# A change to a kernel

A Trainium2 kernel in Tile. Each change is traced through the code before it is run; then its result is given, and at the end why.

## The inputs

From the reference program:

~~~python
D_MODEL = 1024
BATCH = 1
SEQ = 512
DEPTH = 1
N_META = 16
GRID_W = 64
Q_BLOCK = 128
HEAD_DIM = 64
ROPE_THETA = 10000.0
EPS = 1e-6
A_HEADS = 8
A_KV_HEADS = 2
A_GROUP = A_HEADS // A_KV_HEADS
A_WIDTH = A_HEADS * HEAD_DIM
A_KV_WIDTH = A_KV_HEADS * HEAD_DIM
B_HEADS = 4
B_VDIM = 2 * HEAD_DIM
B_WIDTH = B_HEADS * B_VDIM
MIX_WIDTH = A_WIDTH + B_WIDTH
IN_WIDTH = A_WIDTH + 2 * A_KV_WIDTH + 3 * B_WIDTH
D_FF = -(-8 * D_MODEL // (3 * 256)) * 256
MLA_HEADS = 8
MLA_Q_RANK = 384
MLA_KV_RANK = 256
MLA_NOPE_DIM = 64
MLA_ROPE_DIM = 32
MLA_V_DIM = 64
MLA_QK_DIM = MLA_NOPE_DIM + MLA_ROPE_DIM
FOX_HEADS = 8
FOX_HEAD_DIM = 64
FOX_WIDTH = FOX_HEADS * FOX_HEAD_DIM
MIX_WIDTH_2 = MLA_HEADS * MLA_V_DIM + FOX_WIDTH
BLOCK_Q = 128
IN_SPLITS = (MLA_Q_RANK, MLA_KV_RANK, MLA_ROPE_DIM, FOX_WIDTH, FOX_WIDTH, FOX_WIDTH, FOX_HEADS)
IN_WIDTH_2 = sum(IN_SPLITS)
PEER_HEADS = 8
N_KEYS = 128
N_EXPERTS = N_KEYS * N_KEYS
PEER_QDIM = 256
PEER_HALF = PEER_QDIM // 2
def setup_inputs(seed=0):
    out = dict(first_inputs(seed))
    for name, value in second_inputs(seed + 1).items():
        if name != "x":
            out[name + "_2"] = value
    return out
def setup_inputs(seed=0):
    import zlib
    import numpy as np
    out = dict(_drawn_inputs(seed))
    spreads = {}
    factors = {'a_q_norm_g': 8.0,
     'a_k_norm_g': 8.0,
     'b_lambda_k1': 8.0,
     'b_lambda_q2': 8.0,
     'b_ada_2': 7.54,
     'norm1_g_2': 8.0,
     'mla_qa_g_2': 8.0,
     'mla_kva_g_2': 8.0,
     'w_uq_2': 2.899,
     'mla_q_g_2': 8.0,
     'mla_k_g_2': 8.0,
     'fox_q_g_2': 8.0,
     'fox_k_g_2': 8.0,
     'norm2_g_2': 8.0}
    for name, (base, spread) in spreads.items():
        noise = np.random.default_rng([zlib.crc32(name.encode()), seed]).standard_normal(out[name].shape)
        drawn = base * np.exp(spread * noise) if base else spread * noise
        out[name] = __import__('jax').numpy.asarray(drawn.astype(out[name].dtype))
    for name, factor in factors.items():
        out[name] = (out[name] * factor).astype(out[name].dtype)
    return out
~~~

## The kernel

This version passes the check below. Parts that the changes do not touch are left out, as marked.

~~~python
import math
from contextlib import ExitStack, contextmanager
import numpy as np
import concourse.bass as bass
import concourse.tile as tile
from concourse import mybir
F32 = mybir.dt.float32
F32R = mybir.dt.float32r
BF16 = mybir.dt.bfloat16
I32 = mybir.dt.int32
U32 = mybir.dt.uint32
AF = mybir.ActivationFunctionType
OP = mybir.AluOpType
AX = mybir.AxisListType
PSUM = bass.MemoryType.PSUM
DRAM = bass.MemoryType.DRAM
P = 128
NTOK = 512
NMETA = 16
# ... lines 20 to 25 stand in the diff
EARLY = 24
NS = 128
TD = NTOK - NS
NROW = 6
# ... lines 30 to 41 left out
_VECS = ["ga", "gf", "g1", "g2", "bada", "gqa", "gkva", "gsub", "foxq", "foxk", "mlaq", "mlak", "bf"]
_VW = {"ga": 8, "gf": 8, "g1": 8, "g2": 8, "bada": 48, "gqa": 3, "gkva": 2, "gsub": 1, "foxq": 1, "foxk": 1,
# ... lines 44 to 54 left out
def _arrays(i):
# ... lines 56 to 62 left out
    def heads(w, lo, n):
# ... lines 64 to 66 left out
    parts = [np.concatenate([ka, va], 1), qa]
# ... lines 68 to 84 left out
    parts = []
# ... lines 86 to 117 left out
    th = np.float32(10000.0)
# ... lines 119 to 133 left out
class Stream:
# ... lines 135 to 138 left out
        self.tiles, self.parts = {}, {}
        self.nraw, self.extra = 2, None
        self.left = {}
    def add(self, ap, widths, act=None, slow=0):
        first = len(self.pieces)
# ... lines 144 to 171 left out
    def pump(self, n=99):
        nc = self.nc
        self.load()
        while n > 0 and self.split < len(self.pieces):
            j = self.split
            e, off, w, act, slow = self.pieces[j]
            if sum(p[3] is None for p in self.pieces[self.freed:j]) >= self.depth or e >= self.loaded:
                break
            src = self.tiles[e][:, off:off + w]
            if act is not None:
                act(src)
                self.parts[j] = None
            else:
                hi = self.ring.tile([P, 1024], F32R, tag="wh", name="wh")
                lo = self.ring.tile([P, 1024], F32R, tag="wl", name="wl")
                nc.scalar.copy(out=hi[:, :w], in_=src)
                (nc.gpsimd if slow else nc.vector).tensor_tensor(out=lo[:, :w], in0=src, in1=hi[:, :w].bitcast(F32),
                                                                 op=OP.subtract)
                self.parts[j] = (hi, lo)
            self.left[e] -= 1
            self.split += 1
            n -= 1
            self.load()
    def get(self, j):
        while self.split <= j:
            before = self.split
            self.pump(1)
            assert self.split > before, (j, self.split, self.freed)
        return self.parts[j]
    def free(self, j):
        self.freed = max(self.freed, j)
        while self.freed < len(self.pieces) and self.pieces[self.freed][3] is not None and self.freed < self.split:
            self.freed += 1
def _merge(main, filler):
    free = 0.0
# ... lines 207 to 213 left out
    for _ in filler:
# ... lines 215 to 221 left out
def _run(gen):
    while True:
        try:
            next(gen)
        except StopIteration as e:
            return e.value
class Program:
# ... lines 229 to 246 left out
    def part(self, name):
        with self.tc.tile_pool(name="ph" + name, bufs=1) as self.ph:
            yield
    @contextmanager
    def banks(self, name, single, double=0):
        with ExitStack() as ctx:
            ent = lambda **k: ctx.enter_context(self.tc.tile_pool(space=PSUM, **k))
            self.psb = ent(name="psb" + name, bufs=single)
            if double:
                self.pss = ent(name="pss" + name, bufs=double)
            yield
    def slot(self, shape, dt=F32, name="m"):
        return self.mp.tile(shape, dt, tag="m", name=name)
    def pt(self, shape, dt=F32, name="pt"):
        return self.ptp.tile(shape, dt, tag="pt", name=name)
    def tmp(self, shape, dt=F32, name="p"):
        return self.pp.tile(shape, dt, tag="p", name=name)
# ... lines 264 to 267 left out
    def bank(self, shape=(P, 512), name="b"):
        return self.psb.tile(list(shape), F32, tag="b", name=name)
    def bank2(self, name="s2"):
        return self.pss.tile([P, 2, 512], F32, tag="s2", name=name)
# ... lines 272 to 286 left out
    def require(self, U, t):
        spare = self.spare
        while U.get("ready", 0) <= t:
            assert self.fill(), "the filler waits for what waits for it"
        self.spare = max(self.spare, min(spare, 0.0))
    def mm3(self, out, a, b, start, stop):
        mm = self.nc.tensor.matmul
        mm(out=out, lhsT=a[0], rhs=b[0], start=start, stop=False)
        mm(out=out, lhsT=a[0], rhs=b[1], start=False, stop=False)
        mm(out=out, lhsT=a[1], rhs=b[0], start=False, stop=stop)
# ... lines 297 to 299 left out
    def constants(self):
        nc, cp, d = self.nc, self.cp, self.d
        self.ident = cp.tile([P, P], F32, name="ident")
        self.identb = cp.tile([P, P], BF16, name="identb")
        self.maskb = cp.tile([P, P], BF16, name="maskb")
        self.ones = cp.tile([P, P], F32, name="ones")
        self.mhalf = cp.tile([P, 8], F32, name="mhalf")
        nc.vector.memset(self.ones, 1.0)
# ... lines 308 to 316 left out
        self.vt = cp.tile([P, nv], F32, name="vecs")
        nc.scalar.dma_start(out=self.vt, in_=d["vecs"])
        self.v, o = {}, 0
        for n in _VECS:
            self.v[n] = self.vt[:, o:o + _VW[n]]
            o += _VW[n]
        self.mod = cp.tile([P, 48], F32, name="mod")
# ... lines 324 to 336 stand in the diff
        self.rsqrt(r, v, n)
        return r
    def diag(self, r, n):
        dg = self.tmp([P, n * P], name="dg")
        self.nc.vector.tensor_tensor(out=dg.rearrange("p (i q) -> p i q", i=n),
                                     in0=self.ident.unsqueeze(1).to_broadcast([P, n, P]),
                                     in1=r[:, 0:n].unsqueeze(2).to_broadcast([P, n, P]), op=OP.mult)
        return dg
    def spread(self, r, n, ps):
        self.nc.tensor.matmul(out=ps[:, :n * P], lhsT=self.ones, rhs=self.diag(r, n), start=True, stop=True)
    def program(self):
        nc, d = self.nc, self.d
        self.st = st = Stream(nc, self.rawp, self.ringp, 5)
        ch = lambda name: [d[name][i] for i in range(d[name].shape[0])]
        two = [1024, 1024]
        self.pc = pc = {}
        pc["in"] = [st.add(a, two, slow=SLOW[0] if i > 2 else 0) for i, a in enumerate(ch("w_in"))][0]
        xts = [self.slot([P, 4, NKEY], name=f"xt{i}") for i in range(2)]
        self.constants()
        first = st.reserve(0)
        for i in range(2):
            s = slice(1024 * i, 1024 * i + 1024)
            nc.sync.dma_start(out=first[:, s], in_=d["w_in"][0][:, s])
            for j in range(0, 4, 2):
                nc.sync.dma_start(out=xts[i][:, j:j + 2],
                                  in_=d["xt"][i].rearrange("p (k t) -> p k t", k=4)[:, j:j + 2])
        pc["out"] = [st.add(a, two, slow=SLOW[1]) for a in ch("w_out")][0]
        gu, dn, ada = ch("w_gu"), ch("w_dn"), ch("w_ada")
        pc["gu"], pc["dn"] = {}, {}
        self.n_ada = 0
        na = 0
        for h in range(2):
            for f in range(FH):
                pc["gu"][h * FH + f] = st.add(gu[h * FH + f], two)
# ... lines 371 to 373 left out
            parts = [dn[5][:, 1024:2048]] * h + dn[6 * h:5 + 6 * h] + [dn[5][:, 0:1024]] * (1 - h)
            pc["dn"][h] = []
            for a in parts:
                j = st.add(a, two[:a.shape[1] // 1024])
                pc["dn"][h] += range(j, j + a.shape[1] // 1024)
# ... lines 379 to 382 left out
        pc["in2a"] = [st.add(a, two) for a in ch("w_in2a")][0]
        pc["in2f"] = [st.add(a, two, slow=SLOW[2]) for a in ch("w_in2f")][0]
        pc["mla"] = [st.add(a, [576, 512], slow=SLOW[3]) for a in ch("w_mla")]
        pc["o"] = [st.add(a, two, slow=SLOW[4]) for a in ch("w_o")][0]
        pc["pq"] = [st.add(a, two, slow=2) for a in ch("w_pq")][0]
        pu, pv = ch("pu"), ch("pv")
        pc["u"], pc["w"] = {}, {}
        for g in range(EARLY):
            pc["u"][g] = st.add(pu[g], two, slow=1)
# ... lines 392 to 396 left out
            early, late = early[2:], late[n:]
        for i, g in enumerate(self.order):
            n = self.order[i + 1] if i < 63 else 0
# ... lines 400 to 419 stand in the diff
    def x(self, k):
        return self.xr[k // 4][:, k % 4, :]
    def block1(self, xts):
        nc, st, d = self.nc, self.st, self.d
        ga = self.v["ga"]
        self.ah = [self.slot([P, 4, NKEY], F32R, name="ah") for _ in range(2)]
        self.al = [self.slot([P, 4, NKEY], F32R, name="al") for _ in range(2)]
# ... lines 427 to 430 left out
        xrow = [self.pt([P, 1024], name="xrow") for _ in range(5)]
# ... lines 432 to 434 left out
        for i in range(2):
            st.pump(1)
            for k in range(4 * i, 4 * i + 4):
                x = xts[i][:, k % 4, :]
                h, l = self.ah[i][:, k % 4, :], self.al[i][:, k % 4, :]
                nc.scalar.activation(out=h, in_=x, func=AF.Copy, scale=ga[:, k:k + 1])
                nc.vector.scalar_tensor_tensor(out=l, in0=x, scalar=ga[:, k:k + 1], in1=h.bitcast(F32),
                                               op0=OP.mult, op1=OP.subtract)
        self.tab = self.rotary_tables(*loads, self.slot)
        self.rs1 = self.ph.tile([P, 5], F32, name="rs1")
        self.rs1q = self.ph.tile([P, 5], F32, name="rs1q")
        nc.vector.memset(self.rs1, 1.0)
        s1, v = self.small(5), self.small(5)
        for i in range(5):
# ... lines 449 to 452 left out
            else:
                nc.scalar.activation(out=xrow[i][:n], in_=xrow[i][:n], func=AF.Square, accum_out=s1[:n, i:i + 1])
        for n, c in ((P, slice(0, 4)), (NMETA, slice(4, 5))):
# ... lines 456 to 460 left out
        A, B = {"nh": 8, "dv": 64}, [{"nh": 4, "dv": 128} for _ in range(2)]
        self.late = []
        self.mixed = {}
# ... lines 464 to 467 left out
        def filler():
# ... lines 469 to 472 left out
            st.pump()
            self.xr = [self.slot([P, 4, NTOK], name=f"xr{i}") for i in range(2)]
# ... lines 475 to 477 left out
            yield from self.since(32 + LAST1)
            yield from self.out_part(self.pc["out"], range(0, 4))
        self.filler = filler()
# ... lines 481 to 492 stand in the diff
            for j in range(2):
                self.mixed[k + 2 * i + j] = t[:, 0, j], t[:, 1, j]
    def lam(self, lv):
# ... lines 496 to 504 left out
        self.nlam = self.ph.tile([P, 1], F32, name="nlam")
        nc.vector.scalar_tensor_tensor(out=self.nlam, in0=e[:, 1:2], scalar=-lam0, in1=e[:, 0:1],
                                       op0=OP.add, op1=OP.subtract)
        self.gsub = self.ph.tile([P, 1], F32, name="gsubs")
# ... lines 509 to 517 left out
    def rotary_tables(self, tr, gn, new):
        nc = self.nc
        tab = new([P, 2, 2, 4, 64], name="tab")
        meta = self.ph.tile([NMETA, 1, 2, 1, 64], F32, tag="tabm", bufs=2, name="tabm")
        for n, t, tiles, qks in ((P, tab, slice(0, 4), range(2)), (NMETA, meta, slice(4, 5), range(1, 2))):
            m = tiles.stop - tiles.start
            for j, qk in enumerate(qks):
                for h in range(2):
                    g = gn[:n, qk, 32 * h:32 * h + 32].unsqueeze(1).to_broadcast([n, m, 32])
                    g2 = gn[:n, qk, 32 - 32 * h:64 - 32 * h].unsqueeze(1).to_broadcast([n, m, 32])
# ... lines 528 to 553 left out
    def products(self, ps, tok, n, first, width, per, last=False):
        st = self.st
        for k in range(8):
            hi, lo = st.get(first + k // per)
# ... lines 558 to 564 left out
    def head_sq(self, src, n, nh, w):
        nc = self.nc
        sq = self.tmp([P, nh, w], name="hsq")
# ... lines 568 to 579 left out
    def transposed(self, blocks, n, dst, tok, scale=None, rows=P):
        nc = self.nc
        nb = len(blocks)
        ps = self.bank((P, nb, P), name="tps")
# ... lines 584 to 586 left out
    def evac(self, hi, lo, ps, scale=None):
# ... lines 588 to 595 left out
    def proj1(self, U, unit, then={}):
        nc, st = self.nc, self.st
        first = self.pc["in"] + (0, 6, 12)[unit]
# ... lines 599 to 602 left out
        width = kw + dv
        per = 1024 // width
# ... lines 605 to 620 left out
        def keys(i, ps):
            n = P if i < 4 else NMETA
            ks = ps[:n, 0:kw].rearrange("p (h f) -> p h f", h=nk)
# ... lines 624 to 672 left out
    def tend(self, us):
        for e in self.late:
            e[0] += us
            if e[1][0][0] <= e[0]:
                e[1].pop(0)[1]()
        self.late = [e for e in self.late if e[1]]
        return us
# ... lines 680 to 693 left out
        ps = self.bank((P, 4, P), name="tp")
# ... lines 695 to 699 left out
        nc.scalar.copy(out=pt, in_=ps)
    def turn_back(self, os, k, t, scale=None):
        ps = self.bank((P, P), name="ot")
        self.nc.tensor.transpose(out=ps, in_=os, identity=self.ident)
        hi, lo = self.mixed[k]
        self.evac(hi[:, t * P:t * P + P], lo[:, t * P:t * P + P], ps, scale)
    def attend1(self, A, B):
# ... lines 707 to 710 left out
        at = [{} for _ in todo]
# ... lines 712 to 750 left out
        def values(i):
# ... lines 752 to 762 left out
            if u is None and k == 0:
                return
            e["os"] = os = self.ph.tile([P, P], F32, tag="os", bufs=4, name="os")
            if u is None:
# ... lines 767 to 770 left out
            else:
                nc.scalar.activation(out=os, in_=o, func=AF.Copy, scale=e["r"][:, 0:1])
                sq, e["ss"] = self.tmp([P, P], name="osq"), self.small(1)
                nc.scalar.activation(out=sq, in_=os, func=AF.Square, accum_out=e["ss"])
        def norm(i):
            if todo[i][3] is None:
                return
            e = at[i]
            v, r = self.small(1), self.small(1)
            nc.vector.tensor_scalar(out=v, in0=e["ss"], scalar1=1.0 / 128, scalar2=EPS, op0=OP.mult, op1=OP.add)
            self.rsqrt(r, v, 1)
            e["r"] = r
        def normed(i):
            if todo[i][3] is None:
                return
            e = at[i]
            nc.vector.tensor_scalar(out=e["os"], in0=e["os"], scalar1=e["r"], scalar2=None, op0=OP.mult)
        def back(i):
            U, t, h, u = todo[i]
            if u is None:
                if h % 2:
                    if h // 2 not in self.mixed:
                        self.mix_tiles(0, 2)
                    self.turn_back(at[i].pop("os"), h // 2, t)
            else:
                k = 4 + 2 * u + h
                if k not in self.mixed:
                    self.mix_tiles(4 + 2 * u)
# ... lines 799 to 822 stand in the diff
            nc.vector.scalar_tensor_tensor(out=x, in0=ps, scalar=gate[:, k:k + 1], in1=x, op0=OP.mult, op1=OP.add)
    def split_x(self, k, g):
        nc = self.nc
        h, l = self.ah[k // 4][:, k % 4, :], self.al[k // 4][:, k % 4, :]
# ... lines 827 to 859 stand in the diff
        if j == 0:
            self.cb = self.pt([P, 1024], name="cb")
            nc.scalar.activation(out=self.cb, in_=self.cr, func=AF.Silu)
            self.junk = self.pt([P, 1024], name="junk")
        self.n_ada += 1
        junk = self.junk
        nc.vector.scalar_tensor_tensor(out=junk, in0=src, scalar=1.0, in1=self.cb, op0=OP.mult, op1=OP.mult,
                                       accum_out=self.mod[:, j:j + 1])
        if j == 47:
# ... lines 869 to 874 stand in the diff
        nc.gpsimd.dma_start(out=self.cr, in_=bass.AP(tensor=a.tensor, offset=a.offset, ap=[[0, P], [1, 1024]]))
        for half in range(2):
            th = [self.slot([P, 4, NTOK], F32R, name="th") for _ in range(2)]
            tl = [self.slot([P, 4, NTOK], F32R, name="tl") for _ in range(2)]
            eh = [self.pt([P, 2, NTOK], F32R, name="eh") for _ in range(2)]
            el = [self.pt([P, 2, NTOK], F32R, name="el") for _ in range(2)]
            def part(a, e, f):
                return a[f // 4][:, f % 4] if f < 8 else e[(f - 8) // 2][:, (f - 8) % 2]
            def products(ps, j, k):
                hi, lo = st.get(j)
                s = slice(k * P, k * P + P)
                self.mm3(ps, (hi[:, s], lo[:, s]), (self.ah[k // 4][:, k % 4, :], self.al[k // 4][:, k % 4, :]),
                         k == 0, k == 7)
            def gated(f, pss):
                a = self.tmp([P, NTOK], name="gr")
                nc.vector.tensor_tensor(out=a, in0=pss[0], in1=rb, op=OP.mult)
# ... lines 891 to 893 left out
                nc.vector.tensor_tensor(out=t, in0=pss[1], in1=s_, op=OP.mult)
                h, l = part(th, eh, f), part(tl, el, f)
                nc.scalar.copy(out=h, in_=t)
                nc.vector.tensor_tensor(out=l, in0=t, in1=h.bitcast(F32), op=OP.subtract)
                st.pump(2)
            for f in range(FH):
                j = pc["gu"][half * FH + f]
                if half == 0 and f == 0:
                    four = [(self.bank(name="gu"), pc["gu"][i // 2] + i % 2) for i in range(4)]
                    for k in range(8):
                        for ps, i in four:
# ... lines 905 to 923 stand in the diff
                    pss = []
                    for which in range(2):
                        ps = self.bank(name="gu")
                        for k in range(8):
                            products(ps, j + which, k)
                        st.free(j + which + 1)
                        pss.append(ps)
                        st.pump(2)
                else:
                    continue
# ... lines 934 to 961 stand in the diff
        self.late = []
        self.compressed()
        U = [{} for _ in range(6)]
        self.mixed = {}
        self.at_step, self.spare = 0, 0.0
        t = [self.pt([P, 2, NTOK], F32R, name="mix") for _ in range(2)]
        for k in range(2):
            self.mixed[4 + k] = t[0][:, k], t[1][:, k]
        gate = mod[:, 16:24]
        def filler():
# ... lines 972 to 976 left out
            self.xr = [self.slot([P, 4, NTOK], name=f"xr{i}") for i in range(2)]
            for i in range(2):
                nc.scalar.dma_start(out=self.xr[i], in_=xd[i])
            st.pump()
            yield from self.out_part(self.pc["o"], range(4, 8), gate)
            yield from self.since(48 + LAST2)
            yield from self.out_part(self.pc["o"] + 4, range(0, 2), gate)
        self.filler = filler()
# ... lines 985 to 991 stand in the diff
        nc.gpsimd.dma_start(out=pi_, in_=d["pos"])
        pf = self.small(4)
        nc.vector.tensor_copy(out=pf, in_=pi_)
# ... lines 995 to 1005 left out
        c1, c2 = 6.25, 0.033203125
        c3 = 2 * math.pi - c1 - c2
        for w in range(2):
# ... lines 1009 to 1012 left out
            nc.vector.scalar_tensor_tensor(out=rr, in0=kk, scalar=-c2, in1=rr, op0=OP.mult, op1=OP.add)
# ... lines 1014 to 1019 left out
        for qk in range(2):
            for h in range(2):
                g = gn[:, qk, 16 * h:16 * h + 16].unsqueeze(1).to_broadcast([P, 4, 16])
                g2 = gn[:, qk, 16 - 16 * h:32 - 16 * h].unsqueeze(1).to_broadcast([P, 4, 16])
                nc.vector.tensor_tensor(out=self.tab2[:, qk, 0, :, 16 * h:16 * h + 16], in0=sc[:, 1], in1=g, op=OP.mult)
                o = self.tab2[:, qk, 1, :, 16 * h:16 * h + 16]
                if h:
                    nc.vector.tensor_tensor(out=o, in0=sc[:, 0], in1=g2, op=OP.mult)
                else:
                    nc.vector.scalar_tensor_tensor(out=o, in0=sc[:, 0], scalar=-1.0, in1=g2, op0=OP.mult, op1=OP.mult)
        self.gfox = self.ph.tile([P, 1], F32, name="gfox")
        nc.vector.tensor_tensor(out=self.gfox, in0=self.v["foxq"], in1=self.v["foxk"], op=OP.mult)
        self.gmla = self.ph.tile([P, 1], F32, name="gmla")
        nc.vector.memset(self.gmla, 1.0)
        nc.vector.tensor_tensor(out=self.gmla[0:64], in0=self.v["mlaq"][0:64], in1=self.v["mlak"][0:64], op=OP.mult)
    def compressed(self):
        nc, st = self.nc, self.st
        first = self.pc["in2a"]
        ch, cl = self.slot([P, 3, NTOK], F32R, name="cqh"), self.slot([P, 3, NTOK], F32R, name="cql")
        kv = self.slot([P, 2, 2, NTOK], F32R, name="ckv")
# ... lines 1040 to 1042 left out
        def done(b, ps):
            if b < 5:
                acc, j = (aq, b) if b < 3 else (ak, b - 3)
                dst = self.cq if b < 3 else self.ckv
                g = (self.v["gqa"] if b < 3 else self.v["gkva"])[:, j:j + 1]
                if j == 0:
                    nc.scalar.activation(out=acc, in_=ps, func=AF.Square)
                else:
                    sq = self.tmp([P, NTOK], name="csq")
                    nc.scalar.activation(out=sq, in_=ps, func=AF.Square)
                    nc.gpsimd.tensor_tensor(out=acc, in0=acc, in1=sq, op=OP.add)
# ... lines 1054 to 1071 stand in the diff
        nc = self.nc
        self.rq = self.rstd_cols([aq], 4, 384, "rq")
        self.rkv = self.rstd_cols([ak], 4, 256, "rkv")
        self.rq2 = self.ph.tile([P, 4], F32, name="rq2")
        nc.vector.scalar_tensor_tensor(out=self.rq2, in0=self.rq, scalar=1.0 / 96, in1=self.rq, op0=OP.mult, op1=OP.mult)
        self.rkv2 = self.ph.tile([P, 4], F32, name="rkv2")
        nc.vector.scalar_tensor_tensor(out=self.rkv2, in0=self.rkv, scalar=1.0 / 96, in1=self.rkv,
                                       op0=OP.mult, op1=OP.mult)
    def shared_key(self, kf):
        nc = self.nc
        ps = self.bank((P, 4, 40), name="kpt")
        for i in range(4):
            nc.tensor.transpose(out=ps[:, i, :], in_=kf[:, i * P:i * P + P], identity=self.ident[0:40, 0:40])
        self.kpr = self.ph.tile([P, 4, 32], F32, name="kpr")
        self.kss = self.ph.tile([P, 4], F32, name="kss")
        kcf = self.tmp([P, 4, 40], name="kc")
        nc.scalar.copy(out=kcf, in_=ps)
        kc = kcf[:, :, 0:32]
        sq = self.tmp([P, 4, 32], name="ksq")
        nc.vector.tensor_tensor(out=sq, in0=kc, in1=kc, op=OP.mult)
        nc.vector.reduce_sum(out=self.kss, in_=sq, axis=AX.X)
# ... lines 1093 to 1100 left out
    def forget(self, z):
# ... lines 1102 to 1104 left out
        nc.scalar.activation(out=e, in_=e, func=AF.Exp, scale=-1.0)
# ... lines 1106 to 1120 left out
    def forget_sums(self):
        nc, l, tri = self.nc, self.logs, self.tri
        ps = self.bank(name="fc")[0:8]
# ... lines 1124 to 1126 left out
        parts = self.slot([8, 6, NTOK], BF16, name="fparts")
# ... lines 1128 to 1142 left out
    def proj_fox(self, U, unit):
        nc, st = self.nc, self.st
        first = self.pc["in2f"] + 6 * unit
# ... lines 1146 to 1150 left out
        for i in range(8):
# ... lines 1152 to 1157 left out
            sq = self.head_sq(ps[:, 0:256].rearrange("p (h f) -> p h f", h=4), P, 4, 64)
# ... lines 1159 to 1173 left out
    def proj_mla(self, U, unit):
        nc, st = self.nc, self.st
        first = self.pc["mla"][unit]
# ... lines 1177 to 1183 left out
        for i in range(4):
# ... lines 1185 to 1198 left out
            sq = self.tmp([P, 320], name="hsq")
            nc.scalar.activation(out=sq, in_=pj[:, 0:320], func=AF.Square)
            qk = self.tmp([P, 2, 2, 96], name="qk")
            qs, ks = qk[:, 0], qk[:, 1]
# ... lines 1203 to 1232 left out
    def attend2(self, units):
# ... lines 1234 to 1236 left out
        at = [{} for _ in todo]
# ... lines 1238 to 1258 left out
        def exps(i):
            u, t, h = todo[i]
            e, k = at[i], h % 2
            s, nb = e.pop("s")
            n = (t + 1) * P
            e["sum"] = at[i - 1]["sum"] if k else self.small(2)
            e["p"] = self.tmp([P, n], name="prob")
            nc.scalar.activation(out=e["p"], in_=s, func=AF.Exp, bias=nb, accum_out=e["sum"][:, k:k + 1])
        def turn(i):
            u, t, h = todo[i]
            e, k = at[i], h % 2
            e["pt"] = at[i - 1]["pt"] if k else self.pt([P, 2, 4, P], name="pt")
            p = e.pop("p")
            ps = self.bank((P, 4, P), name="tp")
            for j in range(t + 1):
                nc.tensor.transpose(out=ps[:, j, :], in_=p[:, j * P:j * P + P], identity=self.ident)
            nc.scalar.copy(out=e["pt"][:, k, 0:t + 1, :], in_=ps[:, 0:t + 1, :])
        def values(i):
            u, t, h = todo[i]
            e, k = at[i], h % 2
            e["o"] = at[i - 1]["o"] if k else self.bank((P, 2, 64), name="ov")
# ... lines 1280 to 1282 left out
            if k:
                r = self.small(2)
                nc.vector.reciprocal(out=r, in_=e["sum"])
                e["os"] = self.ph.tile([P, P], F32, tag="os", bufs=3, name="os")
                nc.vector.tensor_tensor(out=e["os"].rearrange("p (a b) -> p a b", a=2), in0=e["o"],
                                        in1=r.unsqueeze(2).to_broadcast([P, 2, 64]), op=OP.mult)
        def back(i):
            u, t, h = todo[i]
            if h % 2:
                k = 4 + 2 * u + h // 2 if u < 2 else u - 2
                if k not in self.mixed:
                    self.mix_tiles(k - k % 2)
                self.turn_back(at[i]["os"], k, t)
# ... lines 1296 to 1302 stand in the diff
        for i in range(2):
            nc.scalar.dma_start(out=xe[i], in_=self.xr[i])
        self.iota = self.ph.tile([P, P], F32, name="iota")
        nc.gpsimd.iota(self.iota, pattern=[[1, P]], base=0, channel_multiplier=0, allow_small_or_imprecise_dtypes=True)
        self.iota16 = self.ph.tile([P, 8, 16], BF16, name="iota16")
# ... lines 1308 to 1311 left out
        keys = self.slot([P, 16, P], name="keys")
        nc.gpsimd.dma_start(out=keys, in_=d["keys"].rearrange("p (a n) -> p a n", a=16))
        self.hn = self.pt([P, 1024], name="hn")
        val = self.pt([P, 4, 16, 16], name="val")
        idx = self.pt([P, 4, 16, 16], U32, name="idx")
# ... lines 1317 to 1330 stand in the diff
            qp = self.tmp([P, NTOK], name="qp")
            nc.scalar.copy(out=qp, in_=pss[j])
            if j:
                self.halves(j - 1, prev, keys, val, idx)
# ... lines 1335 to 1339 left out
            prev = qp
            st.pump(2)
        last = (15, prev)
        early = self.early_u()
        self.rows = self.sparse()
# ... lines 1345 to 1353 stand in the diff
        for f in todo:
            f()
        nxt = None
        for i in range(64):
            self.ahead(i + 1)
            if i == 62:
                self.xr = [self.slot([P, 4, NTOK], name=f"xr{i}") for i in range(2)]
# ... lines 1361 to 1363 left out
            if i < 63:
                g = self.order[i + 1]
                if g >= EARLY:
                    nxt = self.weights(i + 1, _run(self.u_phase(g, self.tick)))
                    nxt[1][0]()
                elif nxt is None:
# ... lines 1370 to 1373 left out
            at = dict(zip((3, 5), todo[1:]))
            if i == 63:
                for _ in self.rows:
                    pass
                yt = [self.bank((P, 4, P), name="yt") for _ in range(2)]
# ... lines 1379 to 1381 left out
                for k in range(8):
                    self.finish(k, slice(0, NS), yt[k // 4][:, k % 4, 0:NS])
            if i < 62 and self.order[i + 2] < EARLY:
# ... lines 1385 to 1388 left out
                at[7] = at_end
            self.v_phase(i, w, at)
# ... lines 1391 to 1402 left out
        ps = self.bank((P, 4, P), name="hn")
        for k in range(4):
            nc.tensor.transpose(out=ps[:, k, :], in_=t[:, k, :], identity=self.ident)
        nc.scalar.copy(out=self.hn[:, i * 512:i * 512 + 512].rearrange("p (a b) -> p a b", a=4), in_=ps)
    def halves(self, j, qp, keys, val, idx):
        nc = self.nc
        ps = self.bank((P, 4, P), name="sc")
# ... lines 1410 to 1412 left out
        nc.scalar.copy(out=sc, in_=ps)
# ... lines 1414 to 1433 left out
    def fixed(self, ps, j, n=TD):
        hi, lo = self.st.get(j)
        for k in range(8):
            s = slice(k * P, k * P + P)
            self.mm3(ps[:, 0:n], (hi[:, s], lo[:, s]),
                     (self.ah[k // 4][:, k % 4, NTOK - n:], self.al[k // 4][:, k % 4, NTOK - n:]), k == 0, k == 7)
            yield 0.48
    def u_phase(self, g, tick=None):
        nc, st = self.nc, self.st
# ... lines 1443 to 1498 left out
    def dense_gates(self, t, ee, gt, first):
        nc = self.nc
        ps = self.bank((P, 3, P), name="et")
# ... lines 1502 to 1505 left out
        nc.scalar.copy(out=et[:, 0:3], in_=ps)
# ... lines 1507 to 1509 left out
        def ones(n):
# ... lines 1511 to 1546 left out
        add = nc.vector.tensor_tensor
        add(out=cand[:, :, 0:16], in0=s2, in1=s1[:, :, 0:1].to_broadcast([P, 8, 16]), op=OP.add)
# ... lines 1549 to 1551 left out
        add(out=cand[:, :, 72:80], in0=s1[:, :, 8:16], in1=s2[:, :, 0:1].to_broadcast([P, 8, 8]), op=OP.add)
# ... lines 1553 to 1667 left out
        nc, st = self.nc, self.st
# ... lines 1669 to 1711 left out
~~~

## The check

Each version is built for the chip and then run in the instruction-level simulator with its race detector on. The run must end, and the outputs must be finite and agree with the reference within bounds. A version can fail by a data race, a semaphore race, a deadlock, NaN or inf, wrong values, a read of memory that it has not written, or a refusal by the build. The simulator fills memory that was never written with NaN and refuses most reads of bytes that still belong to an earlier tile. Tile gives a tile its slot at its first write; tiles of one tag take their slots in the order in which the code first writes them, while other ready work may be reordered; a deadlock over slots is found when the kernel is built.

## Change 1, to the kernel above

~~~diff
--- before.py
+++ after.py
@@ -20,6 +20,8 @@
 NKEY = NTOK + NMETA
 HK = NKEY // 2
 EPS = 1e-6
+ALL = slice(0, NTOK)
+HALVES = (slice(0, 256), slice(256, 512))
 NF = 22
 FH = NF // 2
 NE2 = 128
@@ -324,13 +326,13 @@
     def row(self, lo, n):
         a = self.d["rows"][0:1, lo:lo + n]
         return bass.AP(tensor=a.tensor, offset=a.offset, ap=[[0, P], [1, n]])
-    def rstd_cols(self, acc, n, width, name, ps=None):
-        nc = self.nc
-        ps = self.bank((P, 4, 96), name="ssb") if ps is None else ps[:, 0, 0:384].rearrange("p (a b) -> p a b", a=4)
+    def rstd_cols(self, acc, n, width, name, first=0):
+        nc = self.nc
+        ps = self.bank((P, 4, 96), name="ssb")
         for i in range(n):
             for j, a in enumerate(acc):
-                nc.tensor.matmul(out=ps[:, i, :], lhsT=a[:, i * P:(i + 1) * P], rhs=self.ones[:, 0:96],
-                                 start=j == 0, stop=j == len(acc) - 1)
+                nc.tensor.matmul(out=ps[:, i, :], lhsT=a[:, (first + i) * P:(first + i + 1) * P],
+                                 rhs=self.ones[:, 0:96], start=j == 0, stop=j == len(acc) - 1)
         v = self.small(n)
         nc.vector.tensor_scalar(out=v, in0=ps[:, :n, 0], scalar1=1.0 / width, scalar2=EPS, op0=OP.mult, op1=OP.add)
         r = self.cp.tile([P, n], F32, name=name)
@@ -400,20 +402,18 @@
             if n >= EARLY:
                 pc["u"][n] = st.add(pu[n], two, slow=3)
             pc["w"][g] = st.add(pv[g], two, slow=3)
-        with ExitStack() as sb:
-            with self.banks("1", 4, 2):
-                with self.part("1"):
-                    self.block1(xts)
-                sb.enter_context(self.part("2"))
+        with self.part("1"), self.banks("1", 4, 2):
+            self.block1(xts)
+        with self.banks("2", 8):
+            with self.part("2"):
                 self.ffn()
-            if self.stop == "b1":
-                return self.dump()
-            with self.banks("2", 8):
+                if self.stop == "b1":
+                    return self.dump()
                 self.block2()
-        if self.stop == "b2":
-            return self.dump()
-        with self.part("3"), self.banks("3", 4, 2):
-            self.peer()
+                if self.stop == "b2":
+                    return self.dump()
+            with self.part("3"):
+                self.peer()
     def dump(self):
         for k in range(8):
             self.nc.sync.dma_start(out=self.out[k * P:(k + 1) * P, :], in_=self.x(k))
@@ -481,12 +481,6 @@
         self.weave(self.attend1(A, B), lambda i: SL1[0] if i < 32 else SL1[1] if i < 40 else SL1[2] if i < 48 else SL1[3])
         for _ in self.filler:
             pass
-        self.ah = [self.slot([P, 4, NTOK], F32R, name="ah") for _ in range(2)]
-        self.al = [self.slot([P, 4, NTOK], F32R, name="al") for _ in range(2)]
-        def done(k):
-            self.split_x(k, self.v["gf"])
-            self.square(k)
-        _run(self.out_part(self.pc["out"] + 4, range(4, 8), done=done))
     def mix_tiles(self, k, n=1):
         for i in range(n):
             t = self.slot([P, 2, 2, NTOK], F32R, name="mix")
@@ -799,24 +793,29 @@
                 self.turn_back(at[i].pop("os"), k, t, self.gsub)
         yield from _pipeline(len(todo), [(lambda i: turn(i, False, -1), 2), (scores, 0), (lambda i: turn(i, True, -2), 2),
                                          (exps, 0), (combine, 1), (values, 4), (norm, 5), (normed, 6), (back, LAST1)])
-    def out_part(self, first, ks, gate=None, done=None):
+    def out_part(self, first, ks, gate=None, done=None, parts=(ALL,), at={}):
         st = self.st
         per = 1024 // (len(ks) * P)
-        for dblk in range(8):
-            hi, lo = st.get(first + dblk // per)
-            ps = self.bank(name="po")
-            for n, k in enumerate(ks):
-                o = (dblk % per * len(ks) + n) * P
-                self.mm3(ps, (hi[:, o:o + P], lo[:, o:o + P]), self.mixed[k], n == 0, n == len(ks) - 1)
-                yield self.tend(0.65)
-            self.add_x(dblk, ps, gate)
-            if done:
-                done(dblk)
-            if dblk % per == per - 1:
-                st.free(first + dblk // per + 1)
-                st.pump(2)
-    def add_x(self, k, ps, gate):
-        nc, x = self.nc, self.x(k)
+        for i, c in enumerate(parts):
+            n_ = c.stop - c.start
+            for dblk in range(8):
+                hi, lo = st.get(first + dblk // per)
+                ps = self.bank(name="po")[:, 0:n_]
+                for n, k in enumerate(ks):
+                    o = (dblk % per * len(ks) + n) * P
+                    self.mm3(ps, (hi[:, o:o + P], lo[:, o:o + P]), [m[:, c] for m in self.mixed[k]],
+                             n == 0, n == len(ks) - 1)
+                    yield self.tend(3 * n_ / 2400)
+                self.add_x(dblk, ps, gate, c)
+                if done:
+                    done(dblk, c)
+                if dblk % per == per - 1 and i == len(parts) - 1:
+                    st.free(first + dblk // per + 1)
+                    st.pump(2)
+                if (i, dblk) in at:
+                    at[i, dblk]()
+    def add_x(self, k, ps, gate, c):
+        nc, x = self.nc, self.x(k)[:, c]
         if gate is None:
             nc.vector.tensor_tensor(out=x, in0=ps, in1=x, op=OP.add)
         else:
@@ -827,33 +826,57 @@
         nc.scalar.activation(out=h, in_=self.x(k), func=AF.Copy, scale=g[:, k:k + 1])
         nc.vector.scalar_tensor_tensor(out=l, in0=self.x(k), scalar=g[:, k:k + 1], in1=h.bitcast(F32),
                                        op0=OP.mult, op1=OP.subtract)
-    def square(self, k):
-        nc = self.nc
-        sq = (self.pt if k in (0, 7) else self.tmp)([P, NTOK], name="xsq")
-        nc.scalar.activation(out=sq, in_=self.x(k), func=AF.Square)
-        if k == 0:
-            self.acc = [sq]
-        elif k == 7:
-            self.acc.append(sq)
+    def square(self, k, c):
+        nc = self.nc
+        if k in (0, 7):
+            if c.start == 0:
+                self.acc = self.acc + [self.pt([P, NTOK], name="xsq")] if k else [self.pt([P, NTOK], name="xsq")]
+            sq = self.acc[k // 7][:, c]
         else:
-            nc.gpsimd.tensor_tensor(out=self.acc[0], in0=self.acc[0], in1=sq, op=OP.add)
-    def modulated(self, g, shift, scale, name):
-        nc = self.nc
-        gs = self.ph.tile([P, 8], F32, name=name + "g")
+            sq = self.tmp([P, NTOK], name="xsq")[:, c]
+        nc.scalar.activation(out=sq, in_=self.x(k)[:, c], func=AF.Square)
+        if k not in (0, 7):
+            acc = self.acc[0][:, c]
+            nc.gpsimd.tensor_tensor(out=acc, in0=acc, in1=sq, op=OP.add)
+    def norm(self, g, shift, scale, name):
+        nc = self.nc
+        gs = self.cp.tile([P, 8], F32, name=name + "g")
         nc.vector.scalar_tensor_tensor(out=gs, in0=scale, scalar=1.0, in1=g, op0=OP.add, op1=OP.mult)
-        r = self.rstd_cols(self.acc, 4, 1024, name + "r")
-        rb = self.bank(name="rb")
-        self.spread(r, 4, rb)
         self.ah = [self.slot([P, 4, NTOK], F32R, name="ah") for _ in range(2)]
         self.al = [self.slot([P, 4, NTOK], F32R, name="al") for _ in range(2)]
-        for k in range(8):
-            t = self.tmp([P, NTOK], name="ht")
-            nc.vector.scalar_tensor_tensor(out=t, in0=self.x(k), scalar=gs[:, k:k + 1], in1=rb,
+        r, rb = {}, {}
+        def sums(h):
+            r[h] = self.rstd_cols(self.acc, 2, 1024, f"{name}r{h}", 2 * h)
+        def spread(h):
+            rb[h] = self.bank(name="rb")[:, 0:256]
+            self.spread(r[h], 2, rb[h])
+        def block(k, h):
+            c = HALVES[h]
+            t = self.tmp([P, 256], name="ht")
+            nc.vector.scalar_tensor_tensor(out=t, in0=self.x(k)[:, c], scalar=gs[:, k:k + 1], in1=rb[h],
                                            op0=OP.mult, op1=OP.mult)
-            h, l = self.ah[k // 4][:, k % 4, :], self.al[k // 4][:, k % 4, :]
-            nc.scalar.activation(out=h, in_=t, func=AF.Identity, bias=shift[:, k:k + 1])
-            nc.vector.scalar_tensor_tensor(out=l, in0=t, scalar=shift[:, k:k + 1], in1=h.bitcast(F32),
+            hi, lo = self.ah[k // 4][:, k % 4, c], self.al[k // 4][:, k % 4, c]
+            nc.scalar.activation(out=hi, in_=t, func=AF.Identity, bias=shift[:, k:k + 1])
+            nc.vector.scalar_tensor_tensor(out=lo, in0=t, scalar=shift[:, k:k + 1], in1=hi.bitcast(F32),
                                            op0=OP.add, op1=OP.subtract)
+        return sums, spread, block
+    def first_products(self, norm, pss, first):
+        sums, spread, block = norm
+        for h in range(2):
+            c = HALVES[h]
+            for k in range(8):
+                block(k, h)
+                s = slice(k * P, k * P + P)
+                for b, ps in enumerate(pss):
+                    hi, lo = self.st.get(first + b)
+                    self.mm3(ps[:, c], (hi[:, s], lo[:, s]), [a[k // 4][:, k % 4, c] for a in (self.ah, self.al)],
+                             k == 0, k == 7)
+                if h == 0 and k == 1:
+                    sums(1)
+                if h == 0 and k == 4:
+                    spread(1)
+        self.st.free(first + len(pss))
+        self.st.pump(3)
     def ada_piece(self, src):
         nc = self.nc
         j = self.n_ada
@@ -869,6 +892,12 @@
             nc.vector.tensor_tensor(out=self.mod, in0=self.mod, in1=self.v["bada"], op=OP.add)
     def ffn(self):
         nc, st, pc = self.nc, self.st, self.pc
+        self.ah = [self.slot([P, 4, NTOK], F32R, name="ah") for _ in range(2)]
+        self.al = [self.slot([P, 4, NTOK], F32R, name="al") for _ in range(2)]
+        def done(k, c):
+            self.split_x(k, self.v["gf"])
+            self.square(k, c)
+        _run(self.out_part(self.pc["out"] + 4, range(4, 8), done=done))
         rb = self.pt([P, NTOK], name="rbf")
         self.cr = self.pt([P, 1024], name="cr")
         a = self.d["c"]
@@ -905,19 +934,18 @@
                             products(ps, i, k)
                     st.free(pc["gu"][1] + 2)
                     st.pump(2)
-                    aside = self.bank2()
-                    dg = self.diag(self.rstd_cols(self.acc, 4, 1024, "rf", aside), 4)
+                    dg = self.diag(self.rstd_cols(self.acc, 4, 1024, "rf"), 4)
                     continue
                 elif half == 0 and f == 2:
-                    pss = self.bank2()
-                    pss = [pss[:, i] for i in range(2)]
+                    pss = [self.bank(name="gu") for _ in range(2)]
                     for which in range(2):
                         for k in range(8):
                             products(pss[which], j + which, k)
                         st.free(j + which + 1)
                         st.pump(2)
-                    nc.tensor.matmul(out=aside[:, 1], lhsT=self.ones, rhs=dg, start=True, stop=True)
-                    nc.scalar.copy(out=rb, in_=aside[:, 1])
+                    rb_ps = self.bank(name="rb")
+                    nc.tensor.matmul(out=rb_ps, lhsT=self.ones, rhs=dg, start=True, stop=True)
+                    nc.scalar.copy(out=rb, in_=rb_ps)
                     gated(0, [ps for ps, _ in four[0:2]])
                     gated(1, [ps for ps, _ in four[2:4]])
                 elif half or f > 2:
@@ -934,28 +962,38 @@
                 gated(f, pss)
                 if half == 0 and f == 2:
                     self.trig2()
-            b = 0
-            for dblk in range(8):
-                ps = self.bank(name="dn")
+            def down(ps, dblk, c, last):
                 for f in range(FH):
-                    hi, lo = st.get(pc["dn"][half][b // 8])
+                    b = dblk * FH + f
+                    j = pc["dn"][half][b // 8]
+                    hi, lo = st.get(j)
                     s = slice((b % 8) * P, (b % 8) * P + P)
-                    self.mm3(ps, (hi[:, s], lo[:, s]), (part(th, eh, f), part(tl, el, f)), f == 0, f == FH - 1)
-                    b += 1
-                    if b % 8 == 0:
-                        st.free(pc["dn"][half][b // 8 - 1] + 1)
+                    self.mm3(ps[:, c], (hi[:, s], lo[:, s]), (part(th, eh, f)[:, c], part(tl, el, f)[:, c]),
+                             f == 0, f == FH - 1)
+                    if b % 8 == 7 and last:
+                        st.free(j + 1)
                         if dblk < 7:
                             st.pump(2)
-                t = self.tmp([P, NTOK], name="dr")
-                nc.vector.tensor_tensor(out=t, in0=ps, in1=rb, op=OP.mult)
-                (nc.gpsimd if dblk < 6 else nc.vector).tensor_tensor(out=self.x(dblk), in0=self.x(dblk), in1=t, op=OP.add)
+                t = self.tmp([P, NTOK], name="dr")[:, c]
+                nc.vector.tensor_tensor(out=t, in0=ps[:, c], in1=rb[:, c], op=OP.mult)
+                x = self.x(dblk)[:, c]
+                (nc.gpsimd if dblk < 6 else nc.vector).tensor_tensor(out=x, in0=x, in1=t, op=OP.add)
                 if half == 1:
-                    self.square(dblk)
+                    self.square(dblk, c)
+            for dblk in range(6 if half else 8):
+                down(self.bank(name="dn"), dblk, ALL, True)
+        ps = {dblk: self.bank(name="dn") for dblk in (6, 7)}
+        for dblk in (6, 7):
+            down(ps[dblk], dblk, HALVES[0], False)
+        self.norm1 = self.norm(self.v["g1"], self.mod[:, 0:8], self.mod[:, 8:16], "n1")
+        down(ps[6], 6, HALVES[1], True)
+        self.norm1[0](0)
+        down(ps[7], 7, HALVES[1], True)
+        self.norm1[1](0)
         st.pump()
     def block2(self):
         nc, st, d = self.nc, self.st, self.d
         mod = self.mod
-        self.modulated(self.v["g1"], mod[:, 0:8], mod[:, 8:16], "n1")
         xd = self.dr.tile([2, P, 4, NTOK], F32, name="xd")
         for i in range(2):
             nc.scalar.dma_start(out=xd[i], in_=self.xr[i])
@@ -985,7 +1023,10 @@
         self.weave(self.attend2(U), lambda i: 2.0 if i < 16 else 1.4)
         for _ in self.filler:
             pass
-        _run(self.out_part(self.pc["o"] + 6, range(2, 4), gate, self.square))
+        self.norm2 = self.norm(self.v["g2"], mod[:, 24:32], mod[:, 32:40], "n2")
+        sums, spread, _ = self.norm2
+        _run(self.out_part(self.pc["o"] + 6, range(2, 4), gate, self.square, HALVES,
+                           {(1, 3): lambda: sums(0), (1, 7): lambda: spread(0)}))
     def trig2(self):
         nc, d = self.nc, self.d
         pi_ = self.small(4, I32)
@@ -1054,18 +1095,15 @@
                 self.evac(dst[0][:, j], dst[1][:, j], ps, g)
             else:
                 nc.scalar.activation(out=kf, in_=ps[0:40, :], func=AF.Identity, bias=self.v["bf"][0:40])
-        for grp in ((0, 1, 2), (3, 4, 5)):
-            pss = [self.bank(name="c2") for _ in grp]
-            for k in range(8):
-                s = slice(k * P, k * P + P)
-                for b, ps in zip(grp, pss):
-                    hi, lo = st.get(first + b)
-                    self.mm3(ps, (hi[:, s], lo[:, s]),
-                             (self.ah[k // 4][:, k % 4, :], self.al[k // 4][:, k % 4, :]), k == 0, k == 7)
-            st.free(first + grp[-1] + 1)
-            st.pump(3)
-            for b, ps in zip(grp, pss):
-                done(b, ps)
+        pss = [self.bank(name="c2") for _ in range(5)]
+        self.first_products(self.norm1, pss, first)
+        for b, ps in enumerate(pss):
+            done(b, ps)
+        ps = self.bank(name="c2")
+        _run(self.fixed(ps, first + 5, NTOK))
+        st.free(first + 6)
+        st.pump(3)
+        done(5, ps)
         self.late.append([0.0, [(5.0, lambda: self.compressed_rstd(aq, ak)), (7.0, lambda: self.shared_key(kf)),
                                 (14.0, self.forget_sums)]])
     def compressed_rstd(self, aq, ak):
@@ -1296,7 +1334,6 @@
         yield from _pipeline(len(todo), [(turn, 3), (scores, 0), (exps, 0), (values, 5), (back, LAST2)])
     def peer(self):
         nc, st, d, pc = self.nc, self.st, self.d, self.pc
-        self.modulated(self.v["g2"], self.mod[:, 24:32], self.mod[:, 32:40], "n2")
         self.gd = self.dr.tile([TD // 32, 2, P, 64, 32], F32, name="gd")
         self.sd = self.dr.tile([EARLY, P, 2 * TD], F32, name="sd")
         xe = self.dr.tile([2, P, 4, NTOK], F32, name="xe")
@@ -1317,14 +1354,9 @@
         prev = None
         for j in range(16):
             if j == 0:
-                pss = [self.bank(name="qp") for _ in range(2)]
-                for k in range(8):
-                    s = slice(k * P, k * P + P)
-                    for b in range(2):
-                        hi, lo = st.get(pc["pq"] + b)
-                        self.mm3(pss[b], (hi[:, s], lo[:, s]),
-                                 (self.ah[k // 4][:, k % 4, :], self.al[k // 4][:, k % 4, :]), k == 0, k == 7)
-            elif j >= 2:
+                pss = [self.bank(name="qp") for _ in range(4)]
+                self.first_products(self.norm2, pss, pc["pq"])
+            elif j >= 4:
                 pss.append(self.bank(name="qp"))
                 _run(self.fixed(pss[j], pc["pq"] + j, NTOK))
             st.free(pc["pq"] + j + 1)
@@ -1345,9 +1377,7 @@
         self.due = 0.0
         self.gates_of, self.acts_of, self.loaded = {}, {}, -1
         _merge(self.gates(val, idx, last, keys), early)
-        self.yres = [self.bank2(name="yres") for _ in range(2)]
-        self.yres = [t[:, i, 0:TD] for t in self.yres for i in range(2)]
-        self.yres += [self.bank(name="yres")[:, 0:TD] for _ in range(2)]
+        self.yres = [self.bank(name="yres")[:, 0:TD] for _ in range(6)]
         self.yacc = [self.tmp([P, TD], name="yacc") for _ in range(2)]
         st.widen(lambda: self.slot([P, 2048], name="raw3"))
         w, todo = self.weights(0, self.acts_of.pop(0))
~~~

### Trace

1. Hunks in order.
- New `ALL`, `HALVES`.
- `rstd_cols` loses its borrowed `ps`, gains `first`, and takes a bank of tag "b".
- Pools: "1" closes after `block1`; one 8-bank pool "2" covers `ffn`, `block2` and `peer`.
- The tail of `block1`'s `out_part` moves to `ffn`.
- `out_part` and `add_x` take column parts; `square` takes `c`.
- `modulated` becomes `norm`, with closures `sums`, `spread`, `block`, plus `first_products`.
- `ffn` swaps `bank2` for `bank`; `down` splits dblk 6 and 7 of half 1.
- `block2` builds `norm2`; `compressed` uses five banks, then one; `peer` uses four, and `yres` is six single banks.

2. Banks in `ffn`. `four` holds 4 banks. The `rstd_cols` bank makes 5 and frees after `v` is read. At f == 2, `pss` takes 2, then `rb_ps` one: 4+2+1 = 7, or 8 if "ssb" lingers. Later f use two at a time. `dg` is a tmp tile as before. The count fits.

3. Does anything still ask for `bank2`? `self.pss` is now set only by pool "1". The printed users were `aside`, f == 2 and `yres`, all replaced; `block2` already ran with `banks("2", 8)`. The left-out lines of `u_phase`, `sparse` and `v_phase` are not printed, so nothing is claimed there. For `yres`, the old layout had 4 single banks with 2 taken, leaving 2; now 8 − 6 leaves 2.

4. `down`, half 0: dblk 0 to 7 with `ALL`; b = dblk·11 + f reproduces the old counter, and frees occur at b = 7, 15, …, 87. Half 1: dblk 0 to 5 end at b = 65, having freed pieces 0 to 7. The half passes of dblk 6 (b 66 to 76) and 7 (77 to 87) read pieces 8, 9, 10 without freeing. The second passes free piece 8 at b = 71, 9 at 79, 10 at 87. Three pieces are held against a depth of 5, so `get` does not hit its assert. After the loop `half` is 1 and `th`, `eh` are those of half 1, so the closure is right.

5. Same bank, two column groups: `ps[6][:, 0:256]` is finished and read by VectorE; then a start matmul writes 256:512. The Trainium skill (PSUM) says the start clears bits over the whole bank, not data, so the finished half is intact. Does PE collide with VectorE's read? Both use one tile, and same-bank accesses by two engines within a tensor are serialized automatically. In `first_products` every bank runs k = 0..7 for h = 0 to the end before h = 1 starts, so no open sum is cut.

6. `square`: dblk 0 with `c.start == 0` makes `acc = [new]`; dblk 7 at `HALVES[0]` appends; dblk 7 at `HALVES[1]` reuses `acc[1]`. Index k // 7 gives 0 and 1. In `block2`'s parts, part 0 creates both and part 1 reuses them. In `ffn`'s first use c is `ALL`, start 0, which also works. No half is unwritten once its part is done.

7. Who writes what `sums(0)` reads? It reads `acc[:, 0:256]`. For norm1 it comes after `down(7, HALVES[0])`, so that half is complete. For norm2 it fires at (1, 3), after part 0's eight blocks. `sums(1)` runs inside `first_products`, after both last halves. `first = 2 * h` selects columns 256:512 for h = 1. `spread` with n = 2 writes 256 columns of `rb[h]`, exactly what `block` reads.

8. Banks in `compressed`: 5 for `pss`, `rb[0]`, "ssb" at k == 1, `rb[1]` at k == 4: 5+1+1+1 = 8. "ssb" frees after one VectorE read in any case. `peer` needs 4+1+1+1 = 7. With these counts, a wait for a slot points only at work already issued earlier.

9. Stream. `compressed` holds five pieces, never a sixth before `free(first + 5)`. To split piece 4 the unfreed count is 4 < 5. Piece 5 is obtained by `fixed` after the free. In `peer` four are held, and the later `free(pq + j + 1)` with j < 4 does nothing because of `max`. `out_part` with `HALVES`: per = 4, two pieces, freed only in part i == 1.

10. Does moving the bodies break pool lifetimes? `gs` now lives in `cp`, as does `r` with names "n1r0", "n1r1", "n2r0", "n2r1"; norm2's values therefore survive part "2". `rb` banks live in pool "2", still open in `peer`. The tail of `out_part` in `ffn` reads `mixed` (slots) and `xr`, not part "1" tiles. Whether `late` is empty there is decided by left-out lines.

11. Slots. `keys` is now written by DMA before norm2's `ah`/`al`, while `xr` stays live until the last `block`. That is xr 2 + keys 1 + ah/al 4 = 7. `ffn` already holds xr 2 + ah/al 4 + th/tl 4 = 10 at once. So the new set fits, attention tiles being released by earlier work. norm1's `ah` is first written only in `compressed`, when th/tl readers are all issued.

12. `mod`: `norm` now reads `self.mod[:, 8:16]` into `gs` after `down(7, HALVES[0])`, before the closing `st.pump()`. Is the "bada" addition at j == 47 issued by then? The ada entries are added in left-out lines among `gu` and `dn`. Any piece before the last `dn` piece is split by then, since `get` advances in order; a piece added after it would depend on pumps. The printed lines do not place one there, so this is an open risk, not a finding.

13. Operands: `block` has in0 in SBUF and one PSUM input, `rb`. GpSimd in `square` and `down` touches SBUF only (`acc`, `sq`, `t`, `x`). Moving operands are 256 columns of F32R, output within one bank. `done(k, c)` and `square(k, c)` match both callers, and `add_x` gets `c`.

14. Weighing: no printed line gives a certain fault. The riskiest access is the early read of `mod` in `norm`, which in-order `get` covers unless ada pieces trail `dn`. Next is the split bank in `down`, closed by bank-level ordering and the clear-bits-only rule. The forecast is a pass.

Verdict before the run: it passes the check (chance of passing: 75 in 100).

### Result

The version passed the check.

## Why change 1 passed

A near version read memory that it had not written, or went out of bounds:

~~~text
RuntimeError: Attempt to read data for sbuf tensor xsq_10082 (id: 1633) accessed memory that's potentially conflicting with
  - mix_6762 (line 263, 
~~~

From that version to this one:

~~~diff
--- before.py
+++ after.py
@@ -832,5 +832,5 @@
             if c.start == 0:
                 self.acc = self.acc + [self.pt([P, NTOK], name="xsq")] if k else [self.pt([P, NTOK], name="xsq")]
-            sq = self.acc[-1][:, c]
+            sq = self.acc[k // 7][:, c]
         else:
             sq = self.tmp([P, NTOK], name="xsq")[:, c]
~~~

The easiest place to break was `square` under `out_part(..., gate, self.square, HALVES, ...)`. Each part runs dblk 0 to 7, so `square(0, HALVES[1])` comes when `self.acc` already has two tiles. `if c.start == 0:` stops a new tile there, and `sq = self.acc[k // 7][:, c]` picks index 0 for k = 0 and 1 for k = 7.

The near version used `self.acc[-1]`. In part 1, k = 0 therefore wrote columns 256:512 of `acc[1]`. For k = 1, `nc.gpsimd.tensor_tensor(out=acc, in0=acc, in1=sq, op=OP.add)` then read columns 256:512 of `acc[0]`, which nothing had written. Both `xsq` accumulators and the two `mix` tiles that `block2` makes itself come from `self.pt` (those of `mix_tiles` come from `self.slot`), so those bytes could still be an earlier tile's. The message names a read of `xsq_10082` against `mix_6762`, which fits; the GpSimd add as reader is likely, as no instruction is printed.

In `ffn` the old line happened to work: dblk 0 ran once with `ALL`, and at `down(ps[7], 7, HALVES[1], True)` the last tile was the right one. The deciding rule is the stated one of the checker and the message: most reads of bytes that still belong to an earlier tile are refused, this one among them.

On a chip. No chip run of this version is shown, and a pass in the simulator leaves that open.

The trace in hindsight. The forecast was right. Step 6 decided it: "Index k // 7 gives 0 and 1", with part 1 reusing both tiles; this is the very line that separates the two versions. Recounted: 88 down blocks give frees at b = 7 to 87, dblk 5 ends at b = 65, three pieces stay held; banks are 5+1+1+1 = 8 in `compressed` and 4+1+1+1 = 7 in `peer`. Steps 3, 10 and 12 rested partly on left-out lines (`bank2` users, `late`, the ada pieces), and step 11 assumed that attention tiles were released. The pass settles these doubts for the build and the simulator. Step 14 ranked `mod` as riskiest, although the near version failed in `square`.

To carry over. When a loop that creates and fills accumulators is split into column parts, run the first and last block of the second part by hand and check which tile each index picks, since a "last element" index changes meaning once the list is full.
